# A change to a kernel

A Trainium2 kernel in raw Bass. Each change is traced through the code before it is run; then its result is given, and at the end why.

## The inputs

From the reference program:

~~~python
D_MODEL = 1024
BATCH = 1
SEQ = 256
DEPTH = 1
CHUNK = 64
N_HEADS_A = 16
HEAD_A = D_MODEL // N_HEADS_A
WIDTH_A = N_HEADS_A * HEAD_A
D_DECAY_LORA = 64
D_AAA_LORA = 64
D_GATE_LORA = 160
GN_EPS = 64e-5
SPLITS_A = (WIDTH_A, WIDTH_A, WIDTH_A, D_DECAY_LORA, D_AAA_LORA, D_GATE_LORA)
COLS_A = sum(SPLITS_A)
GMLP_CHUNK = 2 * CHUNK
N_GROUPS_B = 8
GROUP_B = 128
WIDTH_B = N_GROUPS_B * GROUP_B
LN_EPS = 1e-5
N_BRANCHES = 2
IN_COLS = COLS_A + 2 * WIDTH_B + N_BRANCHES * D_MODEL
N_EXPERTS = 32
TOP_K = 4
D_FF_EXPERT = D_MODEL
SWIGLU_LIMIT = 7.0
SWIGLU_ALPHA = 1.702
MOE_BLOCK = 128
RMS_EPS = 1e-5
kernel_name = "hybrid_rwkv7_gmlp_gated_moe_block"
_drawn_inputs = setup_inputs
def setup_inputs(seed: int = 0) -> dict:
    key = jax.random.key(seed)
    ks = jax.random.split(key, 32)
    L, D = DEPTH, D_MODEL
    f32 = jnp.float32
    def nrm(k, shape, scale):
        return jax.random.normal(k, shape, f32) * scale
    return {
        "x": jax.random.normal(ks[0], (BATCH, SEQ, D), f32),
        "norm1_g": 1.0 + nrm(ks[1], (L, D), 0.05),
        "w_in": nrm(ks[2], (L, D, IN_COLS), D ** -0.5),
        "b_gate": nrm(ks[3], (L, N_BRANCHES * D), 0.1),
        "time_mix": jax.random.uniform(ks[4], (L, COLS_A), f32),
        "w_decay_up": nrm(ks[5], (L, D_DECAY_LORA, WIDTH_A), D_DECAY_LORA ** -0.5),
        "w0": jax.random.uniform(ks[6], (L, WIDTH_A), f32, minval=-5.0, maxval=-1.0),
        "a_up": nrm(ks[7], (L, D_AAA_LORA, WIDTH_A), D_AAA_LORA ** -0.5),
        "a0": nrm(ks[8], (L, WIDTH_A), 0.1),
        "g_up": nrm(ks[9], (L, D_GATE_LORA, WIDTH_A), D_GATE_LORA ** -0.5),
        "k_k": 0.85 + nrm(ks[10], (L, WIDTH_A), 0.05),
        "k_a": 1.0 + nrm(ks[11], (L, WIDTH_A), 0.05),
        "r_k": nrm(ks[12], (L, WIDTH_A), 0.1),
        "gn_w": 1.0 + nrm(ks[13], (L, WIDTH_A), 0.05),
        "gn_b": nrm(ks[14], (L, WIDTH_A), 0.02),
        "ln_v_g": 1.0 + nrm(ks[15], (L, WIDTH_B), 0.05),
        "ln_v_b": nrm(ks[16], (L, WIDTH_B), 0.02),
        "w_spatial": nrm(ks[17], (L, N_GROUPS_B, GMLP_CHUNK, GMLP_CHUNK), GMLP_CHUNK ** -0.5),
        "b_spatial": 1.0 + nrm(ks[18], (L, N_GROUPS_B, GMLP_CHUNK), 0.1),
        "w_out": nrm(ks[19], (L, D, D), D ** -0.5),
        "norm2_g": 1.0 + nrm(ks[20], (L, D), 0.05),
        "w_router": nrm(ks[21], (L, D, N_EXPERTS), D ** -0.5),
        "b_router": nrm(ks[22], (L, N_EXPERTS), 0.01),
        "w_gate_up": nrm(ks[23], (L, N_EXPERTS, D, 2 * D_FF_EXPERT), D ** -0.5),
        "b_gate_up": nrm(ks[24], (L, N_EXPERTS, 2 * D_FF_EXPERT), 0.02),
        "w_down": nrm(ks[25], (L, N_EXPERTS, D_FF_EXPERT, D), D_FF_EXPERT ** -0.5),
        "b_down": nrm(ks[26], (L, N_EXPERTS, D), 0.02),
        "norm_f_g": 1.0 + nrm(ks[27], (D,), 0.05),
    }
def setup_inputs(seed=0):
    import zlib
    import numpy as np
    out = dict(_drawn_inputs(seed))
    spreads = {}
    factors = {'a0': 2.706, 'gn_b': 3.046, 'ln_v_b': 4.28, 'b_gate_up': 5.598, 'b_down': 6.461}
    for name, (base, spread) in spreads.items():
        noise = np.random.default_rng([zlib.crc32(name.encode()), seed]).standard_normal(out[name].shape)
        drawn = base * np.exp(spread * noise) if base else spread * noise
        out[name] = __import__('jax').numpy.asarray(drawn.astype(out[name].dtype))
    for name, factor in factors.items():
        out[name] = (out[name] * factor).astype(out[name].dtype)
    return out
~~~

## The kernel

This version passes the check below. Parts that the changes do not touch are left out, as marked.

~~~python
import numpy as np
import concourse.bass as bass
from concourse import mybir
from contextlib import ExitStack
T, D = 256, 1024
P = 128
KT = D // P
TB = T // P
HEADS, HD = 16, 64
CH = 64
NCH = T // CH
PAIRS = HEADS * NCH
# ... lines 13 to 17 left out
EXPERTS, TOPK = 32, 4
FF = D
SLOTS = 64
KAPPA = float(np.exp(-0.5))
RMS_EPS, LN_EPS, GN_EPS = 1e-5, 1e-5, 64e-5
LIMIT, ALPHA = 7.0, 1.702
VEC, VROWS = {}, 0
for _name, _n in (("norm1", KT), ("mix_r", KT), ("mix_k", KT), ("mix_v", KT), ("mix_lora", 3),
                  ("w0", KT), ("a0", KT), ("k_k", KT), ("k_a", KT), ("r_k", KT),
                  ("b_ga", KT), ("b_gb", KT), ("gn_w", KT), ("gn_b", KT), ("norm2", KT)):
    VEC[_name] = (VROWS, _n)
# ... lines 29 to 35 stand in the diff
CST_W = _at
def constants():
    c = np.zeros((P, CST_W), np.float32)
    p = np.arange(P)[:, None]
    j = np.arange(P)[None, :]
    def put(name, a):
        at, n = CST[name]
        c[:, at:at + n] = a
    put("ident", p == j)
    s, t = p % CH, j % CH
    put("gmask", np.where(j < CH, s < t, s <= t))
    put("headones", p // HD == j // HD)
    put("before", p < j)
    put("ones", 1.0)
    put("causal", p <= j)
    put("carry", (np.arange(T)[None, :] % CH) != 0)
# ... lines 52 to 57 stand in the diff
          gn_w, gn_b, ln_v_g, ln_v_b, w_spatial, b_spatial, w_out, norm2_g, w_router, b_router,
          w_gate_up, b_gate_up, w_down, b_down, norm_f_g, out):
    fp32, f32r, i32, u32 = mybir.dt.float32, mybir.dt.float32r, mybir.dt.int32, mybir.dt.uint32
    ALU, ACT, AX = mybir.AluOpType, mybir.ActivationFunctionType, mybir.AxisListType
    V, S, G, E = nc.vector, nc.scalar, nc.gpsimd, nc.tensor
    MUL, ADD, SUB = ALU.mult, ALU.add, ALU.subtract
    ctx = ExitStack()
    with ctx:
        KB = 1024
        BASE = 16512
        TOP = 229344
        def at(name, off, cols, dt=fp32, parts=P):
            assert BASE + off + 4 * cols <= TOP, (name, off, cols)
            return nc.alloc_sbuf_tensor_at(name, [parts, cols], dt, offset=BASE + off)
        class Map:
            def __init__(self, lo, hi):
                self.at, self.hi = lo, hi
            def take(self, name, cols, dt=fp32, parts=P):
                t = at(name, self.at, cols, dt, parts)
# ... lines 77 to 82 left out
        vec = keep.take("vec", VROWS + KT)
        dvec = keep.take("dvec", MIXES + KT)
        xacc = keep.take("xacc", TB * D)
        small = keep.take("small", 512)
        WREG = keep.at
        SREG = WREG + 32 * KB
        VREG = SREG + 64 * KB
        HREG = VREG + 8 * KB
        XREG = HREG + 8 * KB
        QREG = XREG + 8 * KB
        wbuf = at("wbuf", WREG, 8 * KT * P)
        m = Map(SREG, VREG)
# ... lines 95 to 97 left out
        BK = m.take("BK", 2 * SYS * HD)
        VC = at("VC", VREG, NCH * KT * HD)
        hT = at("hT", HREG, KT * T)
        XM = at("XM", XREG, KT * T)
        m = Map(QREG, END)
        sg = m.take("sg", 2 * T)
        plast = m.take("plast", SYS)
        FRONT = QREG + 2304
        m1 = Map(FRONT, END)
# ... lines 107 to 117 left out
        dn = [m1.take(f"dn{b}", T) for b in range(2)]
        bf = [m1.take(f"bf{b}", 2 * T) for b in range(2)]
        sqb = [m1.take(f"sqb{b}", T) for b in range(2)]
        csum, kp, kr, b0 = (m1.take(n, T) for n in "csum kp kr b0".split())
# ... lines 122 to 128 stand in the diff
        GA = at("GA", FRONT + 16 * KB, KT * T)
        lng = at("lng", FRONT + 16 * KB, D)
        lnb = at("lnb", FRONT + 20 * KB, D)
        bsp = at("bsp", FRONT + 24 * KB, GROUPS * P)
        wst = at("wst", FRONT + 28 * KB, GROUPS * P)
        al = at("al", FRONT + 32 * KB, 1024)
        xl = at("xl", FRONT + 36 * KB, 1024)
        gu1 = at("gu1", FRONT + 32 * KB, D)
        gu2 = at("gu2", FRONT + 36 * KB, D, parts=GLORA - P)
        prod = at("prod", FRONT + 40 * KB, 256)
        xw = at("xw", FRONT + 41 * KB, SYS * 32)
        zs = [at(f"zs{b}", FRONT + 45 * KB + 2 * KB * b, KT * HD) for b in range(2)]
        rb = at("rb", FRONT + 49 * KB, KT * HD)
        ub = at("ub", FRONT + 51 * KB, KT * HD)
        ysq = at("ysq", FRONT + 53 * KB, KT * HD)
        dg = at("dg", FRONT + 55 * KB, KT * HD)
        yn = [at(f"yn{q}", FRONT + 57 * KB + 2 * KB * q, KT * HD) for q in range(3)]
        squares = at("squares", FRONT + 57 * KB, D)
# ... lines 147 to 155 stand in the diff
        gt = m4.take("gt", T)
        oh = [m4.take(f"oh{b}", TB * 2 * SLOTS) for b in range(2)]
        m4 = Map(QREG + 40 * KB, END)
        biases = m4.take("biases", D)
        bgu, bd = biases[0:2 * EXPERTS, :], biases[2 * EXPERTS:3 * EXPERTS, :]
        nf = at("nf", m4.at, D)
        m5 = Map(m4.at, m4.at + 4 * KB)
# ... lines 163 to 168 left out
        m4 = Map(m4.at + 4 * KB, END)
# ... lines 170 to 172 left out
        xT = [m4.take(f"xT{b}", KT * 2 * SLOTS) for b in range(2)]
        gc, uc, sgm = (m4.take(n, HALF) for n in ("gc", "uc", "sgm"))
        acts = gc
        og = [m4.take(f"og{b}", TB * P) for b in range(2)]
        aT = m4.take("aT", HALF)
        ysl = m4.take("ysl", HALF)
        oht = [m4.take(f"oht{b}", T) for b in range(2)]
        def C(name, rows=slice(0, P)):
            a, n = CST[name]
            return cs_[rows, a:a + n]
        def vcol(name, i=0):
            return vec[:, VEC[name][0] + i:VEC[name][0] + i + 1]
# ... lines 185 to 187 left out
        def bank(b, lo=0, n=512, parts=slice(0, P)):
            return ps[parts, 512 * b + lo:512 * b + lo + n]
        def sem(name):
            return ctx.enter_context(nc.semaphore(name))
        misc = [sem(f"misc_loaded{i}") for i in range(2)]
        x_in = sem("x_in")
        wa_full = [sem(f"wa_full{i}") for i in range(8)]
        names = ("act_ready aff_in at_done at_out b0_ready b_in bk_out bonus_done bv_ready csum_ready d_ready dec_ready dn_ready "
# ... lines 196 to 199 left out
                 "out_done pieces_read plast_out pos_done pos_moved proj_done pv_done q_ready r_done r_out rb_done rk_done "
                 "rn_done rows_in s_done s_out sc_done sig_done sk_done sp_done sp_out sq_ready ss_ready stored sumsq tr_done "
                 "u_done u_out ug_ready up_done up_sig upw_in v_out var_done vc_done vc_out vec_ps vec_ready vn_ready w1_done "
                 "w1_out wr_ready ws_in wst_ps wst_ready x1_ready x21_done x21_out x2_ps x_st xn_ready xrms xt_in xt_out y_done "
                 "y_out yk_done yn_ready ysl_out ysq_out z_copied zeroed ").split()
        sm = {n: sem(n) for n in names}
        ring_full = [sem(f"ring_full{i}") for i in range(RING)]
        class Own:
            def __init__(self, eng):
                self.eng, self.n = eng, {}
            def __call__(self, name):
                self.n[name] = self.n.get(name, 0) + 1
                self.eng.wait_ge(sm[name], self.n[name])
        class Chain:
# ... lines 214 to 219 left out
        dve_chain = sem("dve_chain")
# ... lines 221 to 228 left out
        f_loads = [c0 + 2 * P * i for c0 in (U0, G0 + D, G0) for i in range(4)]
# ... lines 230 to 245 left out
        def hrows(hh):
            return slice(HD * hh, HD * hh + HD)
# ... lines 248 to 262 left out
        GA_v = GA[:, :].rearrange("p (c t) -> p c t", c=KT)
        mb_v = mb[:, :].rearrange("p (c t) -> p c t", c=KT)
        GBs = GB[:, :].rearrange("p (s n) -> p s n", s=SYS)
        by_c = lambda a: a.rearrange("p (c t) -> p c t", c=KT)
# ... lines 267 to 285 stand in the diff
                    eng.wait_ge(sm["npass_ready"], 1)
                    eng.reg_load(count, npass[0:1, 0:1])
                one_pass(0, read_count)
                with eng.If_ne(count, 1):
                    last = eng.value_load(npass[0:1, 0:1], min_val=1, max_val=T // SLOTS)
                    with eng.Fori(1, last) as p:
                        one_pass(p)
        def after(p, e):
            return p * EXPERTS + e
        OUT_BANK, GU_BANK, DN_BANK, MISC_BANK = 0, 4, 6, 7
        WHOLE = 16
        def first_banks(p):
            return (OUT_BANK + 2, OUT_BANK + 3) if isinstance(p, int) else (MISC_BANK, DN_BANK)
        @block.sync
        def _(sp):
            w_in_v = w_in[0].rearrange("(k p) n -> p k n", p=P)
            sp.dma_start(xacc[:, 0:D], x[0, 0:P, :]).then_inc(x_in, 16)
            sp.dma_start(xacc[:, D:2 * D], x[0, P:T, :]).then_inc(x_in, 16)
            sp.dma_start(cs_[:, :], cst).then_inc(misc[0], 16)
            sp.wait_ge(sm["zeroed"], 1)
            for name, src in (("w0", w0[0]), ("a0", a0[0]), ("k_k", k_k[0]), ("k_a", k_a[0]), ("r_k", r_k[0])):
                r = VEC[name][0]
                sp.dma_start(vrow[r:r + KT, :], src.rearrange("(r p) -> r p", p=P)).then_inc(sm["rows_in"], 16)
            for n, (c0, w) in enumerate(a_cols):
                if n >= 8:
                    sp.wait_ge(sm["proj_done"], n - 7)
                sp.dma_start(unit(n % 8).rearrange("p (k n) -> p k n", k=KT)[:, :, 0:w], w_in_v[:, :, c0:c0 + w]).then_inc(unit_sem("a", n), 16)
            for n in range(2):
                sp.wait_ge(sm["proj_done"], NA - 3 if n == 0 else NA)
                sp.dma_start(unit(4 - 4 * n, 4).rearrange("p (k n) -> p k n", k=KT), w_in_v[:, :, V0 + 512 * n:V0 + 512 * (n + 1)]).then_inc(unit_sem("v", n), 16)
            for j, c0 in enumerate(f_loads):
                if j < 4:
                    sp.wait_ge(sm["pv_done"], 2 * (j // 2) + 2)
                else:
                    sp.wait_ge(sm["f_done"], 2 * (j - 4) + 2)
                sp.dma_start(unit((2 * j + 4) % 8, 2).rearrange("p (k n) -> p k n", k=KT), w_in_v[:, :, c0:c0 + 2 * P]).then_inc(unit_sem("f", j), 16)
# ... lines 322 to 347 stand in the diff
                        read_count()
                    before = n - RING if n >= RING else n + RING * (FILLS[n] - 1) - PIECES
                    sp.wait_ge(sm["pieces_read"], p * PIECES + before + 1)
                    load(n)
            more_passes(sp, weights)
            for tb in range(TB):
                for half in range(2):
                    sp.wait_ge(sm["fin_ready"], 2 * tb + half + 1)
                    c0 = HALF * half
                    sp.dma_start(out[0, tb * P:(tb + 1) * P, c0:c0 + HALF], xacc[:, tb * D + c0:tb * D + c0 + HALF]).then_inc(sm["stored"], 16)
            sp.wait_ge(sm["stored"], 64)
        @block.gpsimd
        def _(pool):
            nc.gpsimd.memset(vrow[0:VROWS, :], 0.0).then_inc(sm["zeroed"], 1)
            pool.wait_ge(sm["zeroed"], 1)
            def rows(name, src):
                r = VEC[name][0]
# ... lines 365 to 371 stand in the diff
            pool.dma_start(vrow[r + 2:r + 3, 0:32], time_mix[0:1, 3 * D + 2 * P:COLS_A]).then_inc(misc[1], 16)
            pool.dma_start(upw[0:LORA, :], w_decay_up[0]).then_inc(sm["upw_in"], 16)
            pool.dma_start(upw[LORA:P, :], a_up[0]).then_inc(sm["upw_in"], 16)
            pool.wait_ge(sm["up_done"], KT)
# ... lines 376 to 396 left out
        def _(act):
# ... lines 398 to 408 left out
            for tb in range(TB):
                if tb:
                    act.wait_ge(sm["sumsq"], tb)
                act_(xj[:, :], xacc[:, tb * D:(tb + 1) * D], ACT.Square, accum_out=small[:, tb:tb + 1]).then_inc(sm["sumsq"], 1)
                own("sumsq")
            act.wait_ge(sm["sumsq"], 2)
            act.wait_ge(misc[0], 16)
            act_(small[:, 2:4], small[:, 0:2], ACT.Sqrt, scale=1.0 / D, bias=small[:, 60:61]).then_inc(sm["xrms"], 1)
            own("xrms")
            def unshifted(n, dst, rows=P):
                act.wait_ge(sm["proj_done"], n + 1)
                r = slice(0, rows)
# ... lines 421 to 423 left out
            def lora_sigmoids(c):
                act.wait_ge(sm["up_done"], c + 1)
                cols = slice(c * T, (c + 1) * T)
# ... lines 427 to 492 left out
            for hh in range(2):
                for k in range(2):
                    lo, l0 = HD * hh + 32 * k, 64 * hh + 32 * k
                    act.dma_start(scr_a[l0:l0 + 32].rearrange("l s t -> s l t"), GBs[lo:lo + 32, :, 32 * k:32 * k + 32]).then_inc(sm["lanes_st"], 16)
# ... lines 497 to 515 left out
            for hh in range(2):
                for k in range(2):
                    lo, l0 = HD * hh + 32 * k, 64 * hh + 32 * k
                    act.dma_start(GBs[lo:lo + 32, :, 32 * k:32 * k + 32], scr_x[l0:l0 + 32].rearrange("l s t -> s l t")).then_inc(sm["xt_in"], 16)
# ... lines 520 to 530 left out
            for q in range(NCH):
# ... lines 532 to 544 left out
                act_(small[:, 264 + 8 * q:272 + 8 * q], bank(3, 0, KT), ACT.Sqrt, scale=1.0 / HD, bias=small[:, 62:63]).then_inc(sm["gn_root"], 1)
            def x2_square(tb, half):
                act.wait_ge(sm["o_out"], 2 * tb + half + 1)
                act_(aT[:, :], xacc[:, tb * D + HALF * half:tb * D + HALF * (half + 1)], ACT.Square,
                     accum_out=small[:, 20 + 2 * tb + half:21 + 2 * tb + half]).then_inc(sm["sumsq"], 1)
# ... lines 550 to 554 left out
            def exponent(tb):
                act.wait_ge(sm["neg_max"], tb + 1)
                e_ = slice(tb * EXPERTS, (tb + 1) * EXPERTS)
# ... lines 558 to 574 left out
            def last_slots_out(p):
                act.wait_ge(sm["pieces_read"], p * PIECES + PIECES)
                act_(ysl[:, :], bank(DN_BANK), ACT.Copy).then_inc(sm["ysl_out"], 1)
            def moe(p, read_count=None):
                if read_count is None:
# ... lines 580 to 586 stand in the diff
                        act.wait_ge(sm["oht_done"], after(p, e))
                        act_(oht[(e - 1) % 2][:, :], bank(MISC_BANK, 0, T), ACT.Copy).then_inc(sm["oht_out"], 1)
                        act.wait_ge(sm["at_done"], after(p, e))
                        act_(aT[:, :], bank(DN_BANK), ACT.Copy).then_inc(sm["at_out"], 1)
                    if e == WHOLE and read_count is not None:
                        act.wait_ge(sm["gt_ps"], TB)
                        act_(gt[64:96, :], bank(MISC_BANK, 0, T, slice(64, 96)), ACT.Copy).then_inc(sm["gt_ready"], 1)
                    if e < EXPERTS:
                        act.wait_ge(sm["gc_ready"], after(p, e + 1))
                        act_(sgm[:, :], gc[:, :], ACT.Sigmoid, scale=ALPHA).then_inc(sm["sig_done"], 1)
# ... lines 597 to 601 left out
            done = act.value_load(npass[0:1, 0:1], min_val=1, max_val=T // SLOTS)
# ... lines 603 to 610 left out
        def _(dve):
# ... lines 612 to 617 left out
                V.memset(dec[b][:, 0:NCH * (CH + 1):CH + 1], 1.0).then_inc(sm["ones_set"], 1)
            dve.wait_ge(sm["xrms"], 2)
            link(V.reciprocal(small[:, 4:6], small[:, 2:4]))
            for tb in range(TB):
# ... lines 622 to 628 stand in the diff
                V.tensor_tensor(hT[:, :].rearrange("p (k t) -> p k t", k=KT)[:, :, tb * P:(tb + 1) * P],
                                ps[:, tb * 1024:(tb + 1) * 1024].rearrange("p (k t) -> p k t", k=KT),
                                vec[:, 0:KT].unsqueeze(2).to_broadcast([P, KT, P]), MUL).then_inc(sm["h_ready"], 1)
            first = VEC["mix_r"][0]
            V.tensor_scalar(dvec[:, 0:MIXES], vec[:, first:first + MIXES], -1.0, 1.0, MUL, ADD).then_inc(sm["dvec_ready"], 1)
            first = VEC["k_a"][0]
            V.tensor_scalar(dvec[:, MIXES:MIXES + KT], vec[:, first:first + KT], -1.0, 1.0, MUL, ADD).then_inc(sm["dvec_ready"], 1)
            def mix(n, dst, col, rows=P):
                dve.wait_ge(sm["z_copied"], n + 1)
                r = slice(0, rows)
# ... lines 639 to 646 left out
            def diagonal(c):
                if c >= 2:
                    dve.wait_ge(sm["rn_done"], c - 1)
                V.tensor_tensor(by_q(dn[c % 2][:, :]), C("half_ident").unsqueeze(1).to_broadcast([P, NCH, CH]),
                                small[:, 232 + NCH * c:232 + NCH * (c + 1)].unsqueeze(2).to_broadcast([P, NCH, CH]), MUL).then_inc(sm["dn_ready"], 1)
            def gram_evac(c):
                dve.wait_ge(sm["gram_done"], c + 1)
                for b_, dst in ((4, GB_v), (5, GK_v)):
                    V.tensor_tensor(dst[:, c, :, :], bank(b_).rearrange("p (q t) -> p q t", q=NCH),
                                    C("gmask").unsqueeze(1).to_broadcast([P, NCH, P]), MUL).then_inc(sm["gram_out"], 1)
# ... lines 657 to 660 left out
            for c in range(KT):
                b = c % 2
                cols = slice(c * T, (c + 1) * T)
# ... lines 664 to 666 left out
                V.tensor_tensor_scan(csum[:, :], C("carry"), sw[:, cols], 0.0, MUL, ADD).then_inc(sm["csum_ready"], 1)
# ... lines 668 to 697 left out
            V.tensor_tensor(wst[:, :].rearrange("p (g i) -> p g i", g=GROUPS), ps[:, 4 * 512:6 * 512].rearrange("p (g i) -> p g i", g=GROUPS),
                            C("causal").unsqueeze(1).to_broadcast([P, GROUPS, P]), MUL).then_inc(sm["wst_ready"], 1)
# ... lines 700 to 754 left out
            for lo in (0, HD):
                V.transpose(xw[lo:lo + 32, :].rearrange("s (q t) -> s q t", q=SYS), GBs[lo:lo + 32, :, 0:32]).then_inc(sm["x1_ready"], 1)
# ... lines 757 to 796 left out
            FRONT_C, REST_C = slice(0, 4), slice(4, KT)
# ... lines 798 to 824 left out
            merged(2, slice(0, KT))
# ... lines 826 to 828 left out
            def x2(tb, half):
                dve.wait_ge(sm["out_done"], 2 * tb + half + 1)
                o = xacc[:, tb * D + HALF * half:tb * D + HALF * (half + 1)]
                V.tensor_tensor(o, o, bank(2 * tb + half), ADD).then_inc(sm["o_out"], 1)
# ... lines 833 to 839 left out
            def top4(tb):
                e_ = slice(tb * EXPERTS, (tb + 1) * EXPERTS)
# ... lines 842 to 849 left out
                link(V.tensor_tensor(pk, C("iota_exp").unsqueeze(2).to_broadcast([P, EXPERTS, TOPK]),
# ... lines 851 to 853 left out
            def positions(tb):
                e_ = slice(tb * EXPERTS, (tb + 1) * EXPERTS)
                dve.wait_ge(sm["pos_done"], tb + 1)
                link(V.scalar_tensor_tensor(posm[:, e_], bank(6, 64 + tb * EXPERTS, EXPERTS), 1.0, mask[:, e_], ADD, MUL))
            def gates(tb):
                e_ = slice(tb * EXPERTS, (tb + 1) * EXPERTS)
# ... lines 860 to 864 left out
            def slots_of(pair, tb):
                for i in range(2):
                    e = 2 * pair + i
                    col = tb * EXPERTS + e
                    c0 = tb * 2 * SLOTS + i * SLOTS
                    last = V.tensor_scalar(oh[pair % 2][:, c0:c0 + SLOTS], C("iota_slot")[:, 0:SLOTS], posm[:, col:col + 1], small[:, 24 + tb:25 + tb],
                                           ALU.is_equal, MUL)
                last.then_inc(sm["oh_ready"], 1)
            def passes():
                link(V.reduce_max(small[:, 40:41], bank(MISC_BANK, 0, EXPERTS), AX.X))
                link(V.tensor_scalar(small[:, 41:42], small[:, 40:41], SLOTS + 0.5, 1.0, ALU.is_gt, ADD))
                for k in range(2, T // SLOTS):
                    link(V.scalar_tensor_tensor(small[:, 41:42], small[:, 40:41], k * SLOTS + 0.5, small[:, 41:42], ALU.is_gt, ADD))
                V.tensor_copy(npass[:, 0:1], small[:, 41:42]).then_inc(sm["npass_ready"], 1)
            mT_v = mT[:, :].rearrange("p (k t) -> p k t", k=KT)
            by_k = lambda a: a.rearrange("p (k t) -> p k t", t=2 * SLOTS)
# ... lines 881 to 885 left out
            V.tensor_tensor(wr[:, :].rearrange("p (k n) -> p k n", k=KT), wr[:, :].rearrange("p (k n) -> p k n", k=KT),
                            vec[:, VEC["norm2"][0]:VEC["norm2"][0] + KT].unsqueeze(2).to_broadcast([P, KT, EXPERTS]), MUL).then_inc(sm["wr_ready"], 1)
# ... lines 888 to 899 left out
            def gathered(p, pair, half, b):
                dve.wait_ge(sm["ga_done"], p * EXPERTS + 2 * pair + half + 1)
                r = VROWS + 4 * half
                V.tensor_tensor(by_k(xT[pair % 2][:, :])[:, 4 * half:4 * half + 4, :], by_k(bank(b)),
                                vec[:, r:r + 4].unsqueeze(2).to_broadcast([P, 4, 2 * SLOTS]), MUL).then_inc(sm["xt_out"], 1)
            def weighted_slots(e):
                for tb in range(TB):
                    i = tb * EXPERTS + e
                    last = V.tensor_scalar(og[e % 2][:, tb * P:(tb + 1) * P], C("iota_slot"), posm[:, i:i + 1], gate[:, i:i + 1],
                                           ALU.is_equal, MUL)
                last.then_inc(sm["og_ready"], 1)
            def moe(p, read_count=None):
                if read_count is None:
                    dve.wait_ge(sm["ga_done"], after(p, 0))
                    dve.wait_ge(sm["oht_done"], after(p, 0))
                    V.tensor_scalar(posm[:, :], posm[:, :], float(-SLOTS), None, ADD).then_inc(sm["pos_moved"], 1)
# ... lines 916 to 924 left out
                for e in range(EXPERTS):
                    pair = e // 2 + 1
                    if e >= 2:
                        dve.wait_ge(sm["oht_done"], after(p, e - 1))
                    weighted_slots(e)
                    if pair < EXPERTS // 2:
                        if e % 2 == 0:
                            if pair >= 2:
                                dve.wait_ge(sm["ga_done"], p * EXPERTS + 2 * pair - 2)
                            for tb in range(TB):
                                slots_of(pair, tb)
                        else:
                            gathered(p, pair, 0, MISC_BANK)
                            gathered(p, pair, 1, MISC_BANK)
# ... lines 939 to 945 stand in the diff
                    V.tensor_scalar(uc[:, :], pairs[:, 1, :], LIMIT, -LIMIT, ALU.min, ALU.max).then_inc(sm["gu_read"], 1)
                    dve.wait_ge(sm["gu_read"], after(p, e + 1))
# ... lines 948 to 955 stand in the diff
            dve.wait_ge(sm["nf_in"], 16)
            for tb in range(TB):
                dve.wait_ge(sm["xrms"], 6 + tb)
                link(V.reciprocal(small[:, 24 + tb:25 + tb], small[:, 22 + tb:23 + tb]))
                for half in range(2):
                    c_ = slice(tb * D + HALF * half, tb * D + HALF * (half + 1))
                    V.scalar_tensor_tensor(xacc[:, c_], bank(2 * tb + half), small[:, 24 + tb:25 + tb], nf[:, HALF * half:HALF * (half + 1)], MUL, MUL).then_inc(sm["fin_ready"], 1)
        @block.tensor
        def _(pe):
            mm, tr = E.matmul, E.transpose
            ident = C("ident")
            hv = hT[:, :].rearrange("p (k t) -> p k t", k=KT)
            pe.wait_ge(misc[0], 16)
            for tb in range(TB):
                pe.wait_ge(sm["xn_ready"], tb + 1)
                for k in range(KT):
                    last = tr(ps[:, tb * 1024 + k * P:tb * 1024 + (k + 1) * P], xn[:, tb * D + k * P:tb * D + (k + 1) * P], ident)
                last.then_inc(sm["h_ps"], 1)
# ... lines 974 to 981 stand in the diff
                pe.wait_ge(unit_sem("a", n), unit_filled("a", n))
                earlier = [m_ for m_ in range(n) if proj_bank(m_) == proj_bank(n)]
                if earlier:
# ... lines 985 to 989 left out
            def lora_up(c):
# ... lines 991 to 995 left out
                for b_, rows in ((2, slice(0, LORA)), (3, slice(LORA, P))):
                    last = mm(bank(b_ + 2 * (c % 2), 0, T), upw[rows, c * P:(c + 1) * P], zl[0][rows, :], start=True, stop=True)
                last.then_inc(sm["up_done"], 1)
            def key_norms(c):
                pe.wait_ge(sm["sq_ready"], c + 1)
                for q in range(NCH):
                    for hh in range(2):
                        last = mm(bank(6, NCH * c + q, 1, hrows(hh)), sqb[c % 2][hrows(hh), q * CH:(q + 1) * CH], C("ones", hrows(hh))[:, 0:1], start=True, stop=True)
                last.then_inc(sm["nrm_done"], 1)
            def spread_norms(c):
# ... lines 1006 to 1010 left out
                mm(bank(2, 0, T), C("headones"), dn[c % 2][:, :], start=True, stop=True).then_inc(sm["rn_done"], 1)
            def products(c):
# ... lines 1013 to 1026 left out
                for q in range(NCH):
                    for hh in range(2):
                        last = mm(bank(6, q * HD, HD, hrows(hh)), part(0, q, hh), C("half_ident", hrows(hh)), start=True, stop=True)
                last.then_inc(sm["tr_done"], 1)
                for q in range(NCH):
                    for hh in range(2):
                        mm(bank(7, q * HD, HD, hrows(1 - hh)), part(1, q, hh), C("half_ident", hrows(hh)), start=True, stop=True)
                for q in range(NCH):
                    for hh in range(2):
                        last = mm(bank(7, T + q * HD, HD, hrows(1 - hh)), zv[b][hrows(hh), q * CH:(q + 1) * CH], C("centre", hrows(hh)), start=True, stop=True)
# ... lines 1037 to 1040 left out
                mm(bank(3, 0, T), C("headones"), qb[b][:, :], start=True, stop=True).then_inc(sm["bonus_done"], 1)
# ... lines 1042 to 1083 left out
            def with_x11():
                pe.wait_ge(sm["x1_ready"], 2)
                pe.wait_ge(sm["wst_ready"], 1)
                for s in range(SYS):
                    for lo in (0, HD):
                        last = mm(ps[lo + 32:lo + 64, 4 * 512 + 32 * s:4 * 512 + 32 * (s + 1)], GBs[lo:lo + 32, s, 32:64], xw[lo:lo + 32, 32 * s:32 * (s + 1)], start=True, stop=True)
                last.then_inc(sm["w1_done"], 1)
            def with_x22():
                pe.wait_ge(sm["w1_out"], 2)
                pe.wait_ge(sm["vc_out"], 2 * KT)
                for s in range(SYS):
                    for lo in (0, HD):
                        last = mm(ps[lo:lo + 32, 6 * 512 + 32 * s:6 * 512 + 32 * (s + 1)], xw[lo + 32:lo + 64, 32 * s:32 * (s + 1)], GBs[lo + 32:lo + 64, s, 32:64], start=True, stop=True)
# ... lines 1097 to 1212 left out
            def variances(q):
# ... lines 1214 to 1218 left out
                for c, hh in heads:
                    last = mm(bank(3, c, 1, hrows(hh)), ysq[hrows(hh), c * CH:(c + 1) * CH], C("ones", hrows(hh))[:, 0:1], start=True, stop=True, skip_group_check=True)
                last.then_inc(sm["var_done"], 1)
            def spread_deviation(q):
                pe.wait_ge(sm["d_ready"], q + 1)
                mm(bank(3), C("headones"), dg[:, :], start=True, stop=True).then_inc(sm["rb_done"], 1)
# ... lines 1225 to 1283 left out
            def turn_x2(tb, half):
                pe.wait_ge(sm["o_out"], 2 * tb + half + 1)
                if tb:
                    pe.wait_ge(sm["mT_ready"], 1)
                for k in range(4 * half, 4 * half + 4):
                    last = tr(ps[:, 4 * 512 + k * P:4 * 512 + (k + 1) * P], xacc[:, tb * D + k * P:tb * D + (k + 1) * P], ident)
# ... lines 1290 to 1299 left out
            def residual(tb):
                pe.wait_ge(sm["o_out"], 2 * tb + 2)
                for half in range(2):
                    mm(bank(OUT_BANK + 2 * tb + half), ident, xacc[:, tb * D + HALF * half:tb * D + HALF * (half + 1)], start=False, stop=False, skip_group_check=True)
# ... lines 1304 to 1309 left out
            def gate_rows():
                pe.wait_ge(sm["gate_ready"], 2)
                for tb in range(TB):
                    mm(bank(MISC_BANK, tb * P, P, slice(64, 96)), gate[:, tb * EXPERTS:(tb + 1) * EXPERTS], ident, start=True, stop=True).then_inc(sm["gt_ps"], 1)
            def down_bias():
                pe.wait_ge(sm["gt_ready"], 1)
                for tb in range(TB):
                    for half in range(2):
                        mm(bank(OUT_BANK + 2 * tb + half), gt[64:96, tb * P:(tb + 1) * P], bd[:, HALF * half:HALF * (half + 1)], start=False, stop=False, skip_group_check=True)
# ... lines 1319 to 1321 left out
            mm(bank(6, 64, EXPERTS), C("before"), m0, start=True, stop=True)
            mm(bank(6, 96, EXPERTS), C("ones"), m0, start=True, stop=False, skip_group_check=True).then_inc(sm["pos_done"], 1)
            turn_x2(1, 1)
            logits(1)
            def last_positions():
                pe.wait_ge(sm["mask_ready"], 2)
# ... lines 1328 to 1349 stand in the diff
                    for q in range(2):
                        r = slice(32 * q, 32 * q + 32)
                        mm(bank(GU_BANK + q, 0, 512, slice(64 * half, 64 * half + 64)), ident[r, 32 * q + e:32 * q + e + 1].to_broadcast([32, SLOTS]),
# ... lines 1353 to 1367 stand in the diff
                    pe.wait_ge(sm["oht_out"], after(p, e))
                for tb in range(TB):
                    last = tr(bank(MISC_BANK, tb * P, P), og[e % 2][:, tb * P:(tb + 1) * P], ident)
                last.then_inc(sm["oht_done"], 1)
            def turn_acts(p, e):
# ... lines 1373 to 1380 stand in the diff
                pe.wait_ge(sm["oht_out"], after(p, e + 1))
                for tb in range(TB):
                    for half in range(2):
                        r = slice(64 * half, 64 * half + 64)
                        last = mm(bank(OUT_BANK + 2 * tb + half), oht[e % 2][r, tb * P:(tb + 1) * P], ysl[r, :], start=e == 0 and isinstance(p, int), stop=False, skip_group_check=True)
# ... lines 1386 to 1388 left out
            def moe(p, read_count=None):
                first_pass = read_count is not None
                xt_of = lambda pair, half: p * EXPERTS + 2 * pair + half + 1
                if not first_pass:
                    pe.wait_ge(sm["ysl_out"], after(p, 0))
                    pe.wait_ge(sm["oht_out"], after(p, 0))
# ... lines 1395 to 1400 left out
                for e in range(EXPERTS + 1):
                    pair = e // 2 + 1
                    if e < EXPERTS:
                        if e or not first_pass:
                            pe.wait_ge(sm["gu_read"], after(p, e))
                        for k in range(KT):
# ... lines 1407 to 1409 left out
                            gathering = e % 2 and pair < EXPERTS // 2
                            if gathering and k == 0:
                                pe.wait_ge(sm["oh_ready"], xt_of(pair, 1))
                                if e > 1:
                                    pe.wait_ge(sm["oht_out"], after(p, e - 1))
                                for k_ in range(4):
                                    gather(pair, k_, MISC_BANK, range(TB))
                            if k == 2:
# ... lines 1418 to 1420 left out
                                if e:
                                    if e % 2 == 0:
                                        pe.wait_ge(sm["xt_out"], xt_of(e // 2, 1))
                                    elif gathering:
                                        pe.wait_ge(sm["xt_out"], xt_of(pair, 0))
# ... lines 1426 to 1429 left out
                            if gathering and k == 5:
                                pe.wait_ge(sm["oht_out"], after(p, e))
                                for k_ in range(4, KT):
                                    gather(pair, k_, MISC_BANK, range(TB))
                            if first_pass and e == 2 and k == 0:
                                pe.wait_ge(sm["xt_out"], xt_of(1, 1))
                                mm(bank(MISC_BANK, 0, EXPERTS), C("ones"), m0, start=True, stop=False)
                                mm(bank(MISC_BANK, 0, EXPERTS), C("ones"), m1_, start=False, stop=True).then_inc(sm["pos_done"], 1)
                            if first_pass and e == 2 and k == 1:
                                pe.wait_ge(sm["npass_ready"], 1)
                            if first_pass and e == WHOLE and k == 4:
                                pe.wait_ge(sm["oht_out"], after(p, e))
# ... lines 1442 to 1456 left out
def kernel(**inputs):
# ... lines 1458 to 1464 left out
    for name, a in arrays.items():
        args[name] = nc.dram_tensor(name, a.shape, mybir.dt.from_np(a.dtype), kind="ExternalInput").ap()
# ... lines 1467 to 1470 left out
~~~

## The check

Each version is built for the chip and then run in the instruction-level simulator with its race detector on. The run must end, and the outputs must be finite and agree with the reference within bounds. A version can fail by a data race, a semaphore race, a deadlock, NaN or inf, wrong values, a read of memory that it has not written, or a refusal by the build. The simulator fills memory that was never written with NaN and refuses most reads of bytes that still belong to an earlier tile.

## Change 1, to the kernel above

~~~diff
--- before.py
+++ after.py
@@ -29,7 +29,7 @@
     VROWS += _n
 MIXES = 3 * KT + 3
 CST, _at = {}, 0
-for _name, _n in (("ident", P), ("before", P), ("ones", P), ("iota_slot", 2 * SLOTS), ("iota_exp", EXPERTS),
+for _name, _n in (("ident", P), ("before", P), ("ones", P), ("iota_slot", 2 * SLOTS), ("iota_exp", EXPERTS), ("half_turn", SLOTS),
                   ("gmask", P), ("headones", P), ("causal", P), ("carry", T), ("half_ident", CH), ("centre", CH)):
     CST[_name] = (_at, _n)
     _at += _n
@@ -52,6 +52,7 @@
     put("iota_slot", 1.0 + (np.arange(2 * SLOTS) % SLOTS)[None, :])
     put("iota_exp", np.arange(EXPERTS)[None, :])
     put("half_ident", p % HD == np.arange(HD)[None, :])
+    put("half_turn", p % HD == np.arange(HD)[None, :])
     put("centre", (p % HD == np.arange(HD)[None, :]) - 1.0 / HD)
     return c
 def build(nc, cst, x, norm1_g, w_in, b_gate, time_mix, w_decay_up, w0, a_up, a0, g_up, k_k, k_a, r_k,
@@ -122,7 +123,7 @@
         xn = at("xn", FRONT, TB * D)
         xj = at("xj", FRONT + 8 * KB, D)
         vrow = at("vrow", FRONT + 16 * KB, P)
-        n2row = at("n2row", FRONT + 17 * KB, 2 * P, parts=4)
+        n2row = at("n2row", FRONT + 17 * KB, 4 * P, parts=2)
         vsb = at("vsb", FRONT, TB * D)
         mb = at("mb", FRONT + 8 * KB, KT * T)
         wsr = at("wsr", FRONT + 8 * KB, GROUPS * P)
@@ -147,9 +148,9 @@
         sgb = [at(f"sgb{b}", FRONT + 63 * KB + KB * b, T) for b in range(2)]
         sga = [at(f"sga{b}", FRONT + 65 * KB + KB * b, T) for b in range(2)]
         t1 = at("t1", FRONT + 67 * KB, KT * HD)
-        PIECE = 4 * FF
+        PIECE = 8 * FF
         HALF = D // 2
-        SLOT_AT = [SREG + 16 * KB * i for i in range(4)] + [VREG, QREG + 8 * KB, QREG + 24 * KB, WREG, WREG + 16 * KB, XREG]
+        SLOT_AT = [SREG, SREG + 32 * KB, QREG + 8 * KB, WREG, VREG]
         RING = len(SLOT_AT)
         ring = [at(f"ring{i}", off, PIECE) for i, off in enumerate(SLOT_AT)]
         m4 = Map(CST["gmask"][0] * 4, CST_W * 4)
@@ -267,19 +268,18 @@
         by_q = lambda a: a.rearrange("p (q t) -> p q t", q=NCH)
         def dec_at(b, first):
             return dec[b][:, :].rearrange("p (q t) -> p q t", q=NCH)[:, :, first:first + CH]
-        PIECES = EXPERTS * 6 + 1
+        PIECES = EXPERTS * 3
         FILLS = [len(range(slot, PIECES, RING)) for slot in range(RING)]
+        LAST_PARTS = 4
         def gu_piece(e, i):
-            return i if e == 0 else 6 * e - 2 + i
-        def dn_pieces(e):
-            first = 6 * e + 8 if e < EXPERTS - 1 else PIECES - 3
-            if e < EXPERTS - 1:
-                return [(first, 0, range(4)), (first + 1, 1, range(4))]
-            return [(first, 0, range(4)), (first + 1, 1, range(2)), (first + 2, 1, range(2, 4))]
+            return i if e == 0 else 3 * e - 1 + i
+        def dn_piece(e):
+            return 3 * e + 4 if e < EXPERTS - 1 else PIECES - 1
         def slot_of(n):
             return n % RING
         def fill_of(p, n):
-            return p * FILLS[n % RING] + (n // RING + 1)
+            per_pass = FILLS[n % RING] + (LAST_PARTS - 1) * (n % RING == (PIECES - 1) % RING)
+            return p * per_pass + (n // RING + 1)
         def more_passes(eng, one_pass):
             with eng.register("more_passes") as count:
                 def read_count():
@@ -322,26 +322,26 @@
             for k in range(KT):
                 sp.wait_ge(sm["f_done"], 2 * (8 + k // 2) + 2)
                 sp.dma_start(unit((k + 4) % 8), w_out[0, k * P:(k + 1) * P, :]).then_inc(unit_sem("o", k), 16)
-            gu_v = w_gate_up[0].rearrange("e (k p two) n -> e k p (two n)", p=P, two=2)
-            dn_v = w_down[0].rearrange("e (j p four) n -> e j p (four n)", p=P, four=4)
-            pieces = [gu_v[0, k, :, :] for k in range(KT // 2)]
+            gu_v = w_gate_up[0].rearrange("e (k p four) n -> e k p (four n)", p=P, four=4)
+            dn_v = w_down[0].rearrange("e (p eight) n -> e p (eight n)", p=P, eight=8)
+            pieces = [gu_v[0, 0], gu_v[0, 1]]
             for e in range(1, EXPERTS):
-                pieces += [gu_v[e, k, :, :] for k in range(KT // 2)]
-                pieces += [dn_v[e - 1, j, :, :] for j in range(2)]
-            pieces += [dn_v[EXPERTS - 1, 0, :, :], dn_v[EXPERTS - 1, 1, :, 0:2 * D], dn_v[EXPERTS - 1, 1, :, 2 * D:4 * D]]
+                pieces += [gu_v[e, 0], gu_v[e, 1], dn_v[e - 1]]
+            pieces += [dn_v[EXPERTS - 1]]
             assert len(pieces) == PIECES
             def load(n):
-                lo = 2 * D * (n == PIECES - 1)
-                sp.dma_start(ring[slot_of(n)][:, lo:lo + pieces[n].shape[-1]], pieces[n]).then_inc(ring_full[slot_of(n)], 16)
+                parts = LAST_PARTS if n == PIECES - 1 else 1
+                w = PIECE // parts
+                for i in range(parts):
+                    sp.dma_start(ring[slot_of(n)][:, i * w:(i + 1) * w], pieces[n][:, i * w:(i + 1) * w]).then_inc(ring_full[slot_of(n)], 16)
             sp.wait_ge(sm["y_done"], NCH)
-            for n in range(5):
-                load(n)
+            load(0)
+            load(1)
             sp.wait_ge(sm["m_ready"], KT * NCH)
-            load(5)
-            load(6)
+            load(2)
             sp.wait_ge(sm["out_done"], 2 * TB)
-            for n in range(7, RING):
-                load(n)
+            load(3)
+            load(4)
             def weights(p, read_count=None):
                 for n in range(RING if read_count is not None else 0, PIECES):
                     if read_count is not None and n == PIECES // 2:
@@ -365,7 +365,7 @@
                 pool.dma_start(vrow[r:r + KT, :], src.rearrange("(r p) -> r p", p=P)).then_inc(misc[1], 16)
             rows("norm1", norm1_g[0])
             rows("norm2", norm2_g[0])
-            pool.dma_start(n2row[:, :], norm2_g[0].rearrange("(r p) -> r p", p=2 * P)).then_inc(misc[1], 16)
+            pool.dma_start(n2row[:, :], norm2_g[0].rearrange("(r p) -> r p", p=4 * P)).then_inc(misc[1], 16)
             rows("mix_k", time_mix[0, D:2 * D])
             r = VEC["mix_lora"][0]
             pool.dma_start(vrow[r:r + 2, :], time_mix[0, 3 * D:3 * D + 2 * P].rearrange("(r p) -> r p", p=P)).then_inc(misc[1], 16)
@@ -580,7 +580,7 @@
                     last_slots_out(p - 1)
                 for e in range(EXPERTS + 1):
                     if e >= 2:
-                        n = dn_pieces(e - 2)[-1][0]
+                        n = dn_piece(e - 2)
                         act.wait_ge(sm["pieces_read"], p * PIECES + n + 1)
                         act_(ysl[:, :], bank(DN_BANK), ACT.Copy).then_inc(sm["ysl_out"], 1)
                     if e >= 1:
@@ -622,7 +622,7 @@
                 V.tensor_scalar(xn[:, tb * D:(tb + 1) * D], xacc[:, tb * D:(tb + 1) * D], small[:, 4 + tb:5 + tb], None, MUL).then_inc(sm["xn_ready"], 1)
             dve.wait_ge(sm["vec_ps"], 1)
             V.tensor_copy(vec[:, 0:VROWS], bank(4, 0, VROWS)).then_inc(sm["vec_ready"], 1)
-            V.tensor_copy(vec[:, VROWS:VROWS + KT].rearrange("p (i r) -> p r i", r=2), bank(4, P, KT).rearrange("p (r i) -> p r i", r=2)).then_inc(sm["vec_ready"], 1)
+            V.tensor_copy(vec[:, VROWS:VROWS + KT].rearrange("p (i r) -> p r i", r=4), bank(4, P, KT).rearrange("p (r i) -> p r i", r=4)).then_inc(sm["vec_ready"], 1)
             dve.wait_ge(sm["vec_ready"], 2)
             for tb in range(TB):
                 dve.wait_ge(sm["h_ps"], tb + 1)
@@ -939,7 +939,7 @@
                     if e == 2 and read_count is not None:
                         dve.wait_ge(sm["pos_done"], 3)
                         passes()
-                    n = gu_piece(e, 3)
+                    n = gu_piece(e, 1)
                     dve.wait_ge(sm["pieces_read"], p * PIECES + n + 1)
                     pairs = ps[:, GU_BANK * 512:(GU_BANK + 2) * 512].rearrange("p (f two) -> p two f", two=2)
                     V.tensor_scalar(gc[:, :], pairs[:, 0, :], LIMIT, None, ALU.min).then_inc(sm["gc_ready"], 1)
@@ -948,8 +948,8 @@
                     V.scalar_tensor_tensor(uc[:, :], uc[:, :], 1.0, gc[:, :], ADD, MUL).then_inc(sm["ug_ready"], 1)
                     dve.wait_ge(sm["ug_ready"], after(p, e + 1))
                     dve.wait_ge(sm["sig_done"], after(p, e + 1))
-                    by_row = lambda t: t[:, :].rearrange("q (p r) -> q p r", r=4)
-                    V.tensor_tensor(acts[:, :].rearrange("q (r p) -> q p r", r=4), by_row(uc), by_row(sgm), MUL).then_inc(sm["act_ready"], 1)
+                    by_row = lambda t: t[:, :].rearrange("q (p r) -> q p r", r=8)
+                    V.tensor_tensor(acts[:, :].rearrange("q (r p) -> q p r", r=8), by_row(uc), by_row(sgm), MUL).then_inc(sm["act_ready"], 1)
                 if read_count is not None:
                     read_count()
             more_passes(dve, moe)
@@ -974,8 +974,9 @@
             pe.wait_ge(misc[1], 16 * 6)
             pe.wait_ge(sm["rows_in"], 16 * 11)
             tr(bank(4, 0, VROWS), vrow[0:VROWS, :], ident[0:VROWS, 0:VROWS])
-            tr(bank(4, P, 4), n2row[:, 0:2 * P - 1:2], ident[0:4, 0:4])
-            tr(bank(4, P + 4, 4), n2row[:, 1:2 * P:2], ident[0:4, 0:4]).then_inc(sm["vec_ps"], 1)
+            for r in range(4):
+                last = tr(bank(4, P + 2 * r, 2), n2row[:, r:r + 4 * P - 3:4], ident[0:2, 0:2])
+            last.then_inc(sm["vec_ps"], 1)
             pe.wait_ge(sm["h_ready"], 2)
             def project(n):
                 w = a_cols[n][1]
@@ -1328,22 +1329,22 @@
                 mm(bank(6, 96, EXPERTS), C("before"), m1_, start=False, stop=True, skip_group_check=True).then_inc(sm["pos_done"], 1)
             def gather(pair, k, b, tbs):
                 for tb in tbs:
-                    lo = tb * D + 2 * P * (k // 2) + k % 2
-                    last = mm(bank(b, (k % 4) * 2 * SLOTS, 2 * SLOTS), xacc[:, lo:lo + 2 * P - 1:2], oh[pair % 2][:, tb * 2 * SLOTS:(tb + 1) * 2 * SLOTS],
+                    lo = tb * D + 4 * P * (k // 4) + k % 4
+                    last = mm(bank(b, (k % 4) * 2 * SLOTS, 2 * SLOTS), xacc[:, lo:lo + 4 * P - 3:4], oh[pair % 2][:, tb * 2 * SLOTS:(tb + 1) * 2 * SLOTS],
                               start=tb == 0 and k % 4 == 0, stop=tb == TB - 1, skip_group_check=True)
                 if k % 4 == 3 and TB - 1 in tbs:
                     last.then_inc(sm["ga_done"], 1)
             def gate_up(p, e, k):
-                n, r0 = gu_piece(e, k // 2), 2 * D * (k % 2)
+                n, r0 = gu_piece(e, k // 4), 2 * D * (k % 4)
                 w = ring[slot_of(n)]
-                if k % 2 == 0:
+                if k % 4 == 0:
                     pe.wait_ge(ring_full[slot_of(n)], 16 * fill_of(p, n))
                 x_ = xT[e // 2 % 2][:, (2 * k + e % 2) * SLOTS:(2 * k + e % 2 + 1) * SLOTS]
                 for q in range(2):
                     for half in range(2):
                         last = mm(bank(GU_BANK + q, 0, 512, slice(64 * half, 64 * half + 64)), x_, w[:, r0 + D * half + 512 * q:r0 + D * half + 512 * (q + 1)],
                                   start=k == 0, stop=k == KT - 1, skip_group_check=True)
-                if k % 2:
+                if k % 4 == 3:
                     last.then_inc(sm["pieces_read"], 1)
             def bias(e):
                 for half in range(2):
@@ -1353,15 +1354,16 @@
                            bgu[r, HALF * half:HALF * (half + 1)], start=False, stop=False, skip_group_check=True)
             def down(p, e):
                 pe.wait_ge(sm["at_out"], after(p, e + 1))
-                for n, j, rs in dn_pieces(e):
-                    w = ring[slot_of(n)]
-                    pe.wait_ge(ring_full[slot_of(n)], 16 * fill_of(p, n))
-                    for r in rs:
-                        c0 = r * P + j * SLOTS
-                        for half in range(2):
-                            last = mm(bank(DN_BANK, 0, 512, slice(64 * half, 64 * half + 64)), aT[:, c0:c0 + SLOTS],
-                                      w[:, D * r + 512 * half:D * r + 512 * (half + 1)], start=j == 0 and r == 0, stop=j == 1 and r == 3)
-                    last.then_inc(sm["pieces_read"], 1)
+                n = dn_piece(e)
+                w = ring[slot_of(n)]
+                pe.wait_ge(ring_full[slot_of(n)], 16 * fill_of(p, n))
+                for r in range(8):
+                    if e == EXPERTS - 1 and r and r % 2 == 0:
+                        pe.wait_ge(ring_full[slot_of(n)], 16 * (fill_of(p, n) + r // 2))
+                    for half in range(2):
+                        last = mm(bank(DN_BANK, 0, 512, slice(64 * half, 64 * half + 64)), aT[:, r * SLOTS:(r + 1) * SLOTS],
+                                  w[:, D * r + 512 * half:D * r + 512 * (half + 1)], start=r == 0, stop=r == 7)
+                last.then_inc(sm["pieces_read"], 1)
             def token_rows(p, e):
                 pe.wait_ge(sm["og_ready"], after(p, e + 1))
                 if e:
@@ -1373,8 +1375,10 @@
                 pe.wait_ge(sm["act_ready"], after(p, e + 1))
                 if e:
                     pe.wait_ge(sm["ysl_out"], after(p, e))
-                for j in range(4):
-                    last = tr(bank(DN_BANK, j * P, P), acts[:, j * P:(j + 1) * P], ident)
+                for r in range(8):
+                    for half in range(2):
+                        rows = slice(64 * half, 64 * half + 64)
+                        last = mm(bank(DN_BANK, r * SLOTS, SLOTS, rows), acts[rows, r * 64:(r + 1) * 64], C("half_turn", rows), start=True, stop=True)
                 last.then_inc(sm["at_done"], 1)
             def scatter(p, e):
                 pe.wait_ge(sm["ysl_out"], after(p, e + 1))
~~~

### Trace

1. The hunks in the diff's order.
   - Constants: a new `half_turn`, 64 columns, placed before `gmask` and filled like `half_ident`.
   - `n2row`: from 4 x 256 to 2 x 512 at FRONT+17 KB.
   - Ring: `PIECE` goes from 4*FF to 8*FF, and the ring from ten 16 KB slots to five of 32 KB.
   - `PIECES`, `gu_piece`, `dn_piece`, `LAST_PARTS`, `fill_of`: new numbering. The last piece counts as four fills.
   - Sync queue: new weight views, and `load` issues four DMAs for the last piece. The preloads are regrouped.
   - Pool: the `n2row` load pattern.
   - ACT and DVE: piece numbers in waits, the `vec` permutation, and the `acts` permutation with r=8.
   - PE: four `n2row` transposes into bank 4, stride 4 in `gather`, four k per piece in `gate_up`, one piece in `down`, and sixteen matmuls in `turn_acts` into DN_BANK.

2. Constants and space. `half_turn` adds 256 bytes. CST_W is now 512+32+64+384+256+64+64 = 1376 columns, 5504 bytes. VROWS is 14*8+3 = 115.
   - The visible `keep` items, each rounded up to 32 bytes, are 5504+512+160+8192+2048 = 16416, if lines 77 to 82 take nothing but `cs_`. QREG is then 16416+122880 = 139296 and FRONT is 141600. `t1` ends at 141600+70656 = 212256, against a limit of 229344-16512 = 212832, so 576 bytes stay free.
   - For the MoE map, 139296+40960+8192+22528 = 210976, plus the unseen lines 170 to 172. That total cannot be closed.
   - Is `half_turn` still intact during the MoE? The overlay starts at `CST["gmask"][0] * 4`, and `half_turn` lies below it, so the constant survives. The overlay still holds 768 columns, exactly `gt` plus two `oh`.

3. Ring layout. The slots are SREG..+32 KB, SREG+32..+64 KB, QREG+8..+40 KB, WREG..+32 KB, and VREG..+32 KB, which ends at QREG+8 KB. None overlap, and the union equals the old one.
   - Preloads: pieces 0 and 1 cover SREG after `y_done`, as before. Piece 2 covers QREG+8..40 after `m_ready`, as before. Pieces 3 and 4 come after `out_done`. VREG and HREG are therefore loaded later than before, and WREG and XREG at the same event. This closes.

4. `n2row` grows by 1 KB, to FRONT+19 KB. `xn` and `xj` end at FRONT+12 KB and `vrow` at FRONT+16.5 KB. Whether an early write, such as `upw` or the `dec` ones, falls in FRONT+18..19 KB depends on lines 107 to 117, which are left out.

5. norm2 order. The DMA gives n2row[i,c] = norm2[512i+c]. Transpose r reads columns r, r+4, ..., r+508, which is 128 values, and writes two columns at P+2r+i. The copy moves source (r,i) to destination 4i+r.
   - So vec column VROWS+k holds norm2[512*(k//4)+4p+k%4]. `gather` takes xacc at 512*(k//4)+k%4 with step 4, its last element being lo+508. `gu_v` puts row 512*kk+4p+four at ring column 2048*four, and `r0 = 2 * D * (k % 4)` matches. This closes.

6. Piece order. The list has 2+31*3+1 = 96 entries. Expert 1 has 2 and 3, down 0 is 4, expert 2 has 5 and 6, and down 1 is 7. Down 30 is 94 and expert 31 has 92 and 93. Down 31 is 95. The formulas give 3e-1+i and 3e+4, with 95 for the last.
   - `gate_up` increments `pieces_read` at k=3 and k=7, and `down` once, so a full pass gives 64+32 = 96 increments. DVE waits on `gu_piece(e, 1)`, the k=7 increment.

7. Down arithmetic. Partition 64*half+slot, column c, holds f = 512*half+c. With f = 8p+r, p is 64*half+c//8. `acts` stores column r*64+c//8.
   - The `turn_acts` matmul has K=64, M=64, N=64. It writes partitions 64*half..+64 at columns r*64, so aT[p, r*64+slot] is the wanted value.
   - `dn_v` row 8p+r is at ring column D*r, and `down` multiplies those. `start=r == 0` runs once per half in separate quadrants, and `stop=r == 7`. This closes.
   - The bank collision question: the sixteen writes go to partitions 0..63 and 64..127, so the two row tiles share no bank x quadrant. All are complete groups, with nothing to accumulate. The existing waits on `ysl_out`, `act_ready` and `at_out` still bracket them.

8. Ring counts. Slot 0 holds pieces 0,5,...,95, so FILLS[0] is 20; the others have 19. Piece 95 is in slot 0 and adds three fills, so `per_pass` for slot 0 is 23. First trip: piece 0 waits for 16. Middle: piece 50 waits for 16*11. Last: piece 95 waits for 16*20 = 320, then at r=2, 4, 6 for 336, 352 and 368. Pass 1, piece 0 waits for 16*24 = 384. The totals agree and no wait is unreachable.
   - Reload for the next pass: for n=0, before = 0+5*19-96 = -1, so the wait is p*96, after the whole earlier pass. For n=1, before is -5, piece 91, which was the last in slot 1. Sound.

9. What does 320 mean when it arrives? Piece 90, the earlier fill of slot 0, leaves the semaphore at 16*19 = 304. After `pieces_read` reaches 91, `load(95)` runs:
   `for i in range(parts): sp.dma_start(ring[...][:, i * w:(i + 1) * w], ...).then_inc(ring_full[slot_of(n)], 16)`
   Four DMAs, each of 2048 columns over 128 partitions, are issued back to back with no wait between them. All four raise `ring_full[0]`.
   - PE waits for 320 and reads columns 0..2047 at r=0 and r=1. It waits for 336 and reads 2048..4095, and so on.
   - Could same-queue order make this safe? The Trainium skill's DMA page says that each DMA runs on up to 16 engines that finish independently, each posting +1, and that completion is not FIFO per issuing engine. It warns that two in-flight DMAs sharing a semaphore can let the wait pass before the earlier one has fully landed.
   - For example, part 0 lands on 15 engines and part 1 on one, so the count is 304+15+1 = 320. PE goes on while one engine's partitions of part 0 are missing. The waits at 336 and 352 are equally loose, and only 368 is exact.

10. Does another wait cover it? `down` for e=31 first waits on `at_out`, which concerns ACT. No semaphore names an individual part. In the earlier version the last pieces 190, 191 and 192 fell in slots 0, 1 and 2, with a separate `ring_full` each, so each intermediate wait was met by one DMA only. The ordinary pieces of the new ring also have at most one fill of a semaphore in flight, because the next load waits on `pieces_read`. Piece 95 alone breaks this, and it occurs in every pass, the first included.

11. Ranking. Arithmetic, placement and the reload counts hold where the lines are printed. The unseen neighbours of `n2row` and the MoE tail space remain possible but unsupported. The shared `ring_full[0]` is a printed fault: the waits at 320, 336 and 352 can be met by increments of different DMAs. The values would probably be right in a run with orderly completions, so a race report is the likelier form of failure. The forecast is a semaphore race at the last expert's down weights.

Verdict before the run: it fails with a semaphore race (chance of passing: 22 in 100).

### Result

The version failed with a semaphore race.

~~~text
SemaphoreRace: PE (I-8952) waits for semaphore $237 ring_full0 >= 320, which can be met by SP (I-453) (incremented it to 320) and also by SP (I-456) (incremented it to 368): on hardware the wait may pass after either.
~~~

## Trying a fix

Step 9 found it: I-453 is part 0 of piece 95, reaching 320; I-456 is the last part, reaching 368; I-8952 is the first wait in `down` for that piece. Each part in flight needs its own semaphore; waiting for 368 alone would discard the change's staged reads.

~~~diff
--- before.py
+++ after.py
@@ -206,4 +206,6 @@
         sm = {n: sem(n) for n in names}
         ring_full = [sem(f"ring_full{i}") for i in range(RING)]
+        LAST_PARTS = 4
+        last_full = [sem(f"last_full{i}") for i in range(LAST_PARTS - 1)]
         class Own:
             def __init__(self, eng):
@@ -271,5 +273,4 @@
         PIECES = EXPERTS * 3
         FILLS = [len(range(slot, PIECES, RING)) for slot in range(RING)]
-        LAST_PARTS = 4
         def gu_piece(e, i):
             return i if e == 0 else 3 * e - 1 + i
@@ -279,6 +280,5 @@
             return n % RING
         def fill_of(p, n):
-            per_pass = FILLS[n % RING] + (LAST_PARTS - 1) * (n % RING == (PIECES - 1) % RING)
-            return p * per_pass + (n // RING + 1)
+            return p * FILLS[n % RING] + (n // RING + 1)
         def more_passes(eng, one_pass):
             with eng.register("more_passes") as count:
@@ -334,5 +334,6 @@
                 w = PIECE // parts
                 for i in range(parts):
-                    sp.dma_start(ring[slot_of(n)][:, i * w:(i + 1) * w], pieces[n][:, i * w:(i + 1) * w]).then_inc(ring_full[slot_of(n)], 16)
+                    full = last_full[i - 1] if i else ring_full[slot_of(n)]
+                    sp.dma_start(ring[slot_of(n)][:, i * w:(i + 1) * w], pieces[n][:, i * w:(i + 1) * w]).then_inc(full, 16)
             sp.wait_ge(sm["y_done"], NCH)
             load(0)
@@ -1360,5 +1361,5 @@
                 for r in range(8):
                     if e == EXPERTS - 1 and r and r % 2 == 0:
-                        pe.wait_ge(ring_full[slot_of(n)], 16 * (fill_of(p, n) + r // 2))
+                        pe.wait_ge(last_full[r // 2 - 1], 16 * (p + 1))
                     for half in range(2):
                         last = mm(bank(DN_BANK, 0, 512, slice(64 * half, 64 * half + 64)), aT[:, r * SLOTS:(r + 1) * SLOTS],
~~~

Part 0 alone now raises `ring_full[0]` from 304 to 320; parts 1 to 3 each raise their own `last_full` by 16 per pass. Slot 0 returns to 20 fills per pass, and reloads still follow `pieces_read`. Five ring semaphores plus three stay below the former ten. The remaining risk is a second fault in left-out lines, such as `n2row` overlapping an early write or the MoE tail space; the build and simulation reached the race, which weighs against both. Chance of passing: 88 in 100.

The patched version passed the check.

The run confirms separate semaphores for the four parts in the simulator; the patched version was not run on a chip. The patch cures the fault: each wait at the last expert's down weights has one DMA that can meet it in a pass. It keeps the early start and adds three semaphores and no order between the DMAs. The result does not show whether a second pass ran, so the count `16 * (p + 1)` beyond the first pass is supported by the code only.

## Why change 1 failed

The rule comes from the Trainium skill's DMA page: DMAs finish independently, on up to 16 engines each, and two in flight on one semaphore can let a wait pass before the earlier one has landed. On a chip PE could then multiply stale ring bytes.

The trace in hindsight. Steps 9 and 10 decided it and hold: step 9 has the right counts and step 10 names what protected the old kernel. Step 4 (lines 107 to 117 left out) and step 2's MoE total (lines 170 to 172 left out) stayed open. The patched version keeps that layout, so its pass settles both for the simulator. It also leaves step 7's matmuls and their waits in `turn_acts` unchanged, so the pass supports both. Step 9's example of 15 engines of part 0 plus one of part 1 was not run.

To carry over. When one load is split into several DMAs so that a consumer can start early, check that each part the consumer waits for separately has its own semaphore while other parts are in flight. Intermediate counts on a shared one do not say which part has landed. Parts that are only waited for together may share one, if the wait is for their full count.
